# A change to a kernel

A Trainium2 kernel in Tile for eight cores. Each change is traced through the code before it is run; then its result is given, and at the end why.

## The inputs

From the reference program:

~~~python
D_MODEL = 1024
BATCH = 1
SEQ = 512
DEPTH = 1
D_MIX = D_MODEL
D_HG = D_MIX // 2
HG_HEAD_DIM = 128
HG_HEADS = D_HG // HG_HEAD_DIM
D_RG = D_MIX - D_HG
RG_BLOCKS = 8
RG_BLOCK_DIM = D_RG // RG_BLOCKS
RG_CONV_W = 4
RG_CONV_LEFT = RG_CONV_W // 2
RG_C = 8.0
D_FF = 2816
CHUNK = 64
EPS = 1e-6
N_MOD = 9
IN_COLS = 5 * D_HG + 2 * D_RG
kernel_name = "hymba_hgrn2_rglru_macaron_adaln"
~~~

The reference program's inputs, by name, type and shape, before any split over the cores:

~~~text
x: bfloat16 [1, 512, 1024]
c: bfloat16 [1, 1024]
w_ada: bfloat16 [1, 1024, 9216]
b_ada: bfloat16 [1, 9216]
ffn1_norm: bfloat16 [1, 1024]
ffn1_w1: bfloat16 [1, 1024, 2816]
ffn1_w3: bfloat16 [1, 1024, 2816]
ffn1_w2: bfloat16 [1, 2816, 1024]
mix_norm: bfloat16 [1, 1024]
w_in: bfloat16 [1, 1024, 3584]
hg_lb_fwd: bfloat16 [2, 512]
hg_lb_bwd: bfloat16 [2, 512]
hg_out_norm: bfloat16 [1, 128]
rg_conv_w: bfloat16 [1, 4, 512]
rg_conv_b: bfloat16 [1, 512]
rg_wa_fwd: bfloat16 [1, 8, 64, 64]
rg_ba_fwd: bfloat16 [1, 512]
rg_wx_fwd: bfloat16 [1, 8, 64, 64]
rg_bx_fwd: bfloat16 [1, 512]
rg_lam_fwd: bfloat16 [1, 512]
rg_wa_bwd: bfloat16 [1, 8, 64, 64]
rg_ba_bwd: bfloat16 [1, 512]
rg_wx_bwd: bfloat16 [1, 8, 64, 64]
rg_bx_bwd: bfloat16 [1, 512]
rg_lam_bwd: bfloat16 [1, 512]
w_out: bfloat16 [1, 1024, 1024]
ffn2_norm: bfloat16 [1, 1024]
ffn2_w1: bfloat16 [1, 1024, 2816]
ffn2_w3: bfloat16 [1, 1024, 2816]
ffn2_w2: bfloat16 [1, 2816, 1024]
final_norm: bfloat16 [1024]
~~~

## The kernel

This version passes the check below.

~~~python
import numpy as np
import ml_dtypes
from concourse import mybir
import concourse.bass as bass
F32 = mybir.dt.float32
BF = mybir.dt.bfloat16
U8 = mybir.dt.uint8
AF = mybir.ActivationFunctionType
OP = mybir.AluOpType
ET = mybir.EngineType
G8 = [list(range(8))]
EPS = 1e-6
W8 = ("core_a", "core_b", "hbm")
NPBF = ml_dtypes.bfloat16
LV = 7
LNEXP = "natural_log_exp_and_others"
EXPTH = "exp_and_others"
SILUSET = "silu_and_others"
def input_shard_spec():
    s = {
        "ffn1_w1": (None, None, W8), "ffn1_w3": (None, None, W8), "ffn1_w2": (None, W8, None),
        "ffn2_w1": (None, None, W8), "ffn2_w3": (None, None, W8), "ffn2_w2": (None, W8, None),
        "rg_conv_w": (None, None, W8), "rg_conv_b": (None, W8),
    }
    for d in ("fwd", "bwd"):
        s["rg_wa_" + d] = (None, W8, None, None)
        s["rg_wx_" + d] = (None, W8, None, None)
        s["rg_ba_" + d] = (None, W8)
        s["rg_bx_" + d] = (None, W8)
        s["rg_lam_" + d] = (None, W8)
    return s
def _tables():
    i = np.arange(128)
    u, t = i[:, None], i[None, :]
    X = u ^ t
    fl, ms = [], []
    s64, t64 = (i % 64)[:, None], np.arange(64)[None, :]
    X64 = s64 ^ t64
    for d in (0, 1):
        le = (u <= t) if d == 0 else (u >= t)
        cols = []
        for lv in range(LV):
            m = 1 << lv
            bit = ((t & m) != 0) ^ bool(d)
            cols.append((X < m) & (le == bit))
        cols.append(le)
        cols.append(~le)
        e = np.arange(64)
        for a in (0, 1):
            pl = np.zeros((128, 128), np.float32)
            pl[e + 64 * a, e + 64 * d] = 0.5
            cols.append(pl)
        cols.append((i // 64 == 1 - d)[:, None])
        fl.append(np.concatenate([c.astype(np.float32) for c in cols], 1))
        mk = [X64 == 0]
        for lv in range(LV - 1):
            m = 1 << lv
            strict = (s64 < t64) if d == 0 else (s64 > t64)
            mk.append((X64 >= m) & (X64 < 2 * m) & strict)
        mk.append(np.broadcast_to((i < 64)[:, None] if d == 0 else (i >= 64)[:, None], (128, 64)))
        ms.append(np.concatenate([c.astype(np.uint8) for c in mk], 1))
    return np.stack(fl).astype(NPBF), np.stack(ms)
def _static():
    i = np.arange(128)
    ident = (i[:, None] == i[None, :]).astype(np.float32)
    dup = ((i[:, None] % 64) == (i[None, :] % 64)).astype(np.float32)
    return np.concatenate([ident, dup, np.ones((128, 128), np.float32)], 1).astype(NPBF)
def kernel(tc, ins, outs):
    with tc.manual_schedule(engines={ET.Activation, ET.PE, ET.DVE, ET.SP, ET.Pool}):
        _body(tc, ins, outs)
def _body(tc, ins, outs):
    nc = tc.nc
    V, S, P, T, Q = nc.vector, nc.scalar, nc.gpsimd, nc.tensor, nc.sync
    out = outs[0]
    tabs_np, mask_np = _tables()
    ntab = tabs_np.shape[2]
    tabs_d = nc.inline_tensor(tabs_np, name="tabs")
    mask_d = nc.inline_tensor(mask_np, name="msk")
    stat_d = nc.inline_tensor(_static(), name="stat")
    with (
        tc.sbuf_pool(name="sb", bufs=1) as sb,
        tc.sbuf_pool(name="wk", bufs=2) as wk,
        tc.psum_pool(name="psp", bufs=3) as psp,
        tc.psum_pool(name="pse", bufs=2) as pse,
        tc.psum_pool(name="pss", bufs=2) as pss_,
        tc.psum_pool(name="ps1", bufs=1) as ps1,
    ):
        ring = [0]
        def psum(name="p", dt=F32, shape=(128, 512), pool=None):
            if pool is None:
                pool = (psp, pse, pss_, psp, pse, pss_, psp)[ring[0] % 7]
                ring[0] += 1
            return pool.tile(list(shape), dt, name=name, tag="p")
        def warm(n, rhs, pool=None):
            d = psum("pw", pool=pool) if pool else ps1.tile([128, 512], F32, name="po")
            for _ in range(n):
                T.matmul(d[:], lhsT=rhs[:, 0:128], rhs=rhs, start=True, stop=True)
        kp = lambda ap: ap.rearrange("(k p) c -> p k c", p=128)
        rows = lambda ap: ap.rearrange("(j p) -> j p", p=128)
        zer = sb.tile([128, 512], BF, name="zer")
        st1 = sb.tile([32, 128], BF, name="st1")
        st2 = sb.tile([64, 128], BF, name="st2")
        V.memset(st1[:], 0.0)
        V.memset(zer[:], 0.0)
        V.memset(st2[:], 0.0)
        stat = sb.tile([128, 384], BF, name="stat")
        ident, dup, ones = stat[:, 0:128], stat[:, 128:256], stat[:, 256:384]
        x_sb = sb.tile([128, 4, 1024], BF, name="x_sb", tag="hev2")
        for j in range(4):
            Q.dma_start(out=x_sb[:, j, :], in_=ins["x"][0, j * 128:(j + 1) * 128, :])
        S.dma_start(out=stat[:], in_=stat_d[:, :])
        S.dma_start(out=st1[0:8, :], in_=rows(ins["c"][0]))
        S.dma_start(out=st1[8:16, :], in_=rows(ins["ffn1_norm"][0]))
        pid = Q.partition_id()
        head = pid // 2
        dr = pid % 2
        Q.dma_start(out=st1[16:18, :], in_=rows(ins["b_ada"][0, bass.ds(pid * 256, 256)]))
        wadaA = sb.tile([128, 8, 256], BF, name="wadaA")
        Q.dma_start(out=wadaA[:], in_=kp(ins["w_ada"][0])[:, :, bass.ds(pid * 256, 256)])
        xo = sb.tile([64, 1024], BF, name="xo")
        w1, w3, w2 = [None, None], [None, None], [None, None]
        def load_ffn(n, gate=None):
            f = "ffn%d_" % (n + 1)
            w1[n] = sb.tile([128, 8, 352], BF, name=f + "w1", tag="w1")
            w3[n] = sb.tile([128, 8, 352], BF, name=f + "w3", tag="w3")
            w2[n] = sb.tile([128, 3, 1024], BF, name=f + "w2", tag="w2")
            if gate is not None:
                for w in (w1[n], w3[n], w2[n]):
                    V.tensor_copy(w[0:1, 0, 0:1], gate)
            r1, r3 = kp(ins[f + "w1"][0]), kp(ins[f + "w3"][0])
            for k in (slice(0, 4), slice(4, 8)):
                if n == 0 and k.start:
                    yield
                Q.dma_start(out=w1[n][:, k, :], in_=r1[:, k, :])
                Q.dma_start(out=w3[n][:, k, :], in_=r3[:, k, :])
            Q.dma_start(out=w2[n][:, 0:2, :], in_=kp(ins[f + "w2"][0, 0:256]))
            Q.dma_start(out=w2[n][0:96, 2, :], in_=ins[f + "w2"][0, 256:352])
        loads1 = load_ffn(0)
        next(loads1)
        Q.dma_start(out=st2[0:7, :], in_=rows(ins["b_ada"][0, bass.ds(pid * 896 + 2048, 896)]))
        Q.dma_start(out=st2[33:35, :], in_=ins["hg_lb_fwd"][:, bass.ds(head * 128, 128)])
        Q.dma_start(out=st2[35:37, :], in_=ins["hg_lb_bwd"][:, bass.ds(head * 128, 128)])
        gates = [(P if j == 2 or i == 0 and j == 1 else Q, st2[37 + j:38 + j, 64 * i:64 * i + 64], ins["rg_%s_%s" % (nm, d)][0:1, :])
                 for i, d in enumerate(("fwd", "bwd")) for j, nm in enumerate(("ba", "bx", "lam"))]
        for eng, o, i in gates:
            if eng is Q:
                Q.dma_start(out=o, in_=i)
        pool_small = [(o, i) for eng, o, i in gates if eng is P]
        mhalf = sb.tile([128, 2], F32, name="mhalf")
        epst = sb.tile([128, 2], F32, name="epst")
        P.memset(mhalf[:, 0:1], -0.5)
        P.memset(mhalf[:, 1:2], -1.0)
        P.memset(epst[:, 0:1], EPS)
        P.memset(epst[:, 1:2], 1e-18)
        P.dma_start(out=st2[8:16, :], in_=rows(ins["mix_norm"][0]))
        P.dma_start(out=st2[16:24, :], in_=rows(ins["ffn2_norm"][0]))
        P.dma_start(out=st2[24:32, :], in_=rows(ins["final_norm"]))
        P.dma_start(out=st2[32:33, :], in_=ins["hg_out_norm"][0:1, :])
        for a in (0, 64):
            P.dma_start(out=st2[40:44, a:a + 64], in_=ins["rg_conv_w"][0])
            P.dma_start(out=st2[44:45, a:a + 64], in_=ins["rg_conv_b"][0:1, :])
        def mods_mm(w, ntile, name):
            pm = psum("pm" + name)
            for j in range(ntile):
                for k in range(8):
                    T.matmul(pm[:, j:j + 1], lhsT=w[:, k, j * 128:(j + 1) * 128], rhs=cs[:, k:k + 1],
                             start=(k == 0), stop=(k == 7))
            return pm
        def mods_send(pm, ntile, bias, name):
            mine = sb.tile([128, ntile], F32, name="mm" + name)
            V.tensor_tensor(mine[:], pm[:, 0:ntile], bias, OP.add)
            ev = sb.tile([128, 8, ntile], F32, name="me" + name)
            with tc.collective(replica_groups=G8, shared_outs=[ev[:]], sems=1, stream="m" + name) as cc:
                inc = cc.remote_dma_broadcast_einops(ev[:], mine[:], remote_sem=cc.sems[0], repeat="R p f -> S p R f")
                cc.wait_inc(cc.sems[0], inc, acquire=[ev[:]])
            return mine, ev[:].rearrange("p r j -> p (r j)")
        ssq = sb.tile([128, 4], F32, name="ssq")
        mse = sb.tile([128, 4], F32, name="mse")
        rst = sb.tile([128, 4], F32, name="rst")
        xT = sb.tile([128, 8, 512], BF, name="xT", tag="fe")
        def square(j):
            scr = wk.tile([128, 1024], BF, name="scr")
            xj = x_sb[:, j, :]
            if j != 1:
                S.activation(scr[:], xj, AF.Square, accum_out=ssq[:, j:j + 1])
            else:
                V.scalar_tensor_tensor(scr[:], xj, 1.0, xj, OP.mult, OP.mult, accum_out=ssq[:, j:j + 1])
        def rstd(j):
            V.tensor_scalar(mse[:, j:j + 1], ssq[:, j:j + 1], 1.0 / 1024, EPS, OP.mult, OP.add)
            P.tensor_tensor(rst[:, j:j + 1], mse[:, j:j + 1], mhalf[:, 0:1], OP.pow)
            if j != 1:
                o, i = pool_small.pop()
                P.dma_start(out=o, in_=i)
        def scale(j):
            xj = x_sb[:, j, :]
            V.tensor_scalar(xj, xj, rst[:, j:j + 1], None, OP.mult)
        def turn(j):
            pt = psum("pt%d" % j, BF, (128, 8, 128))
            for k in range(8):
                T.transpose(pt[:, k, :], x_sb[:, j, k * 128:(k + 1) * 128], ident)
            return pt
        def place(j, pt, a, b, eng):
            eng(xT[:, a:b, j * 128:(j + 1) * 128], pt[:, a:b, :])
        S.preload_act_table_set(SILUSET)
        warm(8, zer[:])
        square(0)
        rstd(0)
        square(1)
        p1 = psum("pst1", BF, (128, 32))
        T.transpose(p1[:], st1[:], ident[0:32, 0:32])
        rstd(1)
        scale(0)
        v1 = sb.tile([128, 18], F32, name="v1")
        V.tensor_copy(v1[:], p1[:, 0:18])
        cs = sb.tile([128, 8], BF, name="cs")
        square(2)
        S.activation(cs[:], v1[:, 0:8], AF.Silu)
        square(3)
        rstd(2)
        scale(1)
        pt0 = turn(0)
        pt1 = turn(1)
        place(0, pt0, 0, 8, S.copy)
        scale(2)
        rstd(3)
        place(1, pt1, 0, 8, V.tensor_copy)
        scale(3)
        pt2 = turn(2)
        warm(1, zer[:])
        pm = mods_mm(wadaA, 2, "a")
        place(2, pt2, 0, 8, S.copy)
        mineA, evA = mods_send(pm, 2, v1[:, 16:18], "a")
        pt3 = turn(3)
        warm(2, zer[:])
        V.tensor_copy(w1[0][0:1, 4, 0:1], mineA[0:1, 0:1])
        V.tensor_copy(w3[0][0:1, 4, 0:1], mineA[0:1, 0:1])
        place(3, pt3, 0, 8, V.tensor_copy)
        ga1 = sb.tile([128, 8], F32, name="ga1")
        V.scalar_tensor_tensor(ga1[:], evA[:, 8:16], 1.0, v1[:, 8:16], OP.add, OP.mult)
        wa = sb.tile([128, 128], BF, name="wa")
        wx = sb.tile([128, 128], BF, name="wx")
        rxp = sb.tile([128, 516], BF, name="rxp")
        V0 = sb.tile([128, 4, 128], BF, name="V0")
        V1 = sb.tile([128, 4, 128], BF, name="V1")
        f3 = sb.tile([128, 3, 512], BF, name="f3")
        Sin = sb.tile([128, 4, 128], BF, name="Sin")
        for t in (wa, wx, rxp, V0, V1, Sin):
            P.memset(t[:], 0.0)
        P.memset(f3[:, 1, :], 1.0)
        vdr = V.partition_id() % 2
        pdr = P.partition_id() % 2
        for _ in loads1:
            pass
        Q.dma_start(out=xo[:], in_=ins["x"][0, bass.ds(pid * 64, 64), :])
        wadaB = sb.tile([128, 8, 896], BF, name="wadaB", tag="wbig")
        Q.dma_start(out=wadaB[:], in_=kp(ins["w_ada"][0])[:, :, bass.ds(pid * 896 + 2048, 896)])
        win = sb.tile([128, 8, 512], BF, name="win")
        wg = sb.tile([128, 8, 512], BF, name="wg")
        winr = kp(ins["w_in"][0])
        Q.dma_start(out=win[:, :, 128:256], in_=winr[:, :, bass.ds(dr * 512 + head * 128 + 512, 128)])
        Q.dma_start(out=win[:, :, bass.ds(dr * 64 + 384, 64)], in_=winr[:, :, bass.ds(pid * 64 + 3072, 64)])
        Q.dma_start(out=win[:, :, bass.ds(448 - dr * 64, 64)], in_=winr[:, :, bass.ds(pid * 64 + 2560, 64)])
        Q.dma_start(out=win[:, :, 0:128], in_=winr[:, :, bass.ds(head * 128, 128)])
        tabs = sb.tile([128, ntab], BF, name="tabs")
        Q.dma_start(out=tabs[:], in_=tabs_d.rearrange("d p c -> p d c")[:, bass.ds(dr, 1), :].rearrange("p d c -> p (d c)"))
        msk = sb.tile([128, 8, 64], U8, name="msk")
        Q.dma_start(out=msk[:].rearrange("p l t -> p (l t)"), in_=mask_d.rearrange("d p c -> p d c")[:, bass.ds(dr, 1), :].rearrange("p d c -> p (d c)"))
        for tl, nm in ((wa, "wa"), (wx, "wx")):
            Q.dma_start(out=tl[0:64, 0:64], in_=ins["rg_%s_fwd" % nm][0, 0])
            Q.dma_start(out=tl[64:128, 64:128], in_=ins["rg_%s_bwd" % nm][0, 0])
        Q.dma_start(out=win[:, :, 256:384], in_=winr[:, :, bass.ds(head * 128 + 1536, 128)])
        h1 = sb.tile([128, 8, 512], BF, name="h1", tag="hev")
        for k in range(8):
            if k % 3 == 1:
                S.activation(h1[:, k, :], xT[:, k, :], AF.Identity, scale=ga1[:, k:k + 1], bias=evA[:, k:k + 1])
            else:
                V.tensor_scalar(h1[:, k, :], xT[:, k, :], ga1[:, k:k + 1], evA[:, k:k + 1], OP.mult, OP.add)
        MT = [(0, 128), (128, 128), (256, 96)]
        FORD = [0, 4, 1, 5, 2, 6, 3, 7]
        PC = [(0, 2), (2, 4), (4, 6), (6, 7), (7, 8)]
        def ffn_up(n, rhs, ksplit, mid=None, late=None, after=None):
            hid = sb.tile([128, 3, 512], BF, name="hid%d" % n, tag="hid")
            acc = [(psum("pa"), psum("pb")) for _ in MT]
            def mm(mi, which, k):
                m0, mw = MT[mi]
                w = (w1, w3)[which][n]
                T.matmul(acc[mi][which][0:mw, :], lhsT=w[:, k, m0:m0 + mw], rhs=rhs(k), start=(k == 0), stop=(k == 7))
            for k in range(ksplit):
                for mi in range(3):
                    for which in range(2):
                        mm(mi, which, k)
                if k == 1 and after:
                    after()
            for mi, (m0, mw) in enumerate(MT):
                for which in range(2):
                    for k in range(ksplit, 8):
                        mm(mi, which, k)
                pa, pb = acc[mi]
                sl = wk.tile([128, 512], BF, name="sl")
                if late is None:
                    S.activation(sl[0:mw], pa[0:mw, :], AF.Silu)
                    V.tensor_tensor(hid[0:mw, mi, :], sl[0:mw], pb[0:mw, :], OP.mult)
                else:
                    rsb, bias = late
                    za = wk.tile([128, 512], F32, name="za")
                    V.tensor_tensor(za[0:mw], pa[0:mw, :], rsb[0:mw], OP.mult)
                    S.activation(sl[0:mw], za[0:mw], AF.Silu, bias=bias[0:mw, mi:mi + 1])
                    zb = wk.tile([128, 512], BF, name="zb")
                    V.tensor_tensor(zb[0:mw], pb[0:mw, :], rsb[0:mw], OP.mult)
                    V.scalar_tensor_tensor(hid[0:mw, mi, :], zb[0:mw], bias[0:mw, 3 + mi:4 + mi], sl[0:mw], OP.add, OP.mult)
                if mi == 1 and mid is not None:
                    mid()
            return hid
        def residual(xold, sums, gate, ga, name, send, lag=2, last=False, filler=None, defer=None, sel=slice):
            xnew = sb.tile([128, 8, 64], F32, name="x" + name, tag="xres" + name[-1])
            xg = sb.tile([128, 8, 64], BF, name="xg" + name, tag="xg")
            sq = wk.tile([128, 8, 2, 64] if last else [128, 8, 64], BF, name="sq%d" % last)
            pss = ps1.tile([128, 1 if last else 64], F32, name="po")
            def ss(a, b):
                for d in range(a, b):
                    if last:
                        T.matmul(pss[:], lhsT=sq[:, d].rearrange("p e t -> p (e t)"), rhs=ones[:, 0:1],
                                 start=(d == 0), stop=(d == 7))
                    else:
                        T.matmul(pss[:], lhsT=ones, rhs=sq[:, d, :], start=(d == 0), stop=(d == 7))
            def turn_out(c):
                pt = psum("pfin", BF, (128, 128))
                for h in range(2):
                    T.transpose(pt[h * 64:h * 64 + 64, :], xg[:, c + 4 * h, :], ident)
                S.copy(fin[:, c * 128:c * 128 + 128], pt[:])
                send(c)
            if last:
                fin = send.fin
            late = []
            for a, b, pr in sums:
                if len(late) >= lag:
                    ss(*late.pop(0))
                late.append((a, b))
                ds = sel(a, b)
                if gate is None:
                    V.tensor_tensor(xnew[:, ds, :], pr[:].rearrange("p (d t) -> p d t", t=64), xold[:, ds, :], OP.add)
                else:
                    for d in range(a, b):
                        V.scalar_tensor_tensor(xnew[:, d, :], pr[:, (d - a) * 64:(d - a + 1) * 64], gate[:, d:d + 1],
                                               xold[:, d, :], OP.mult, OP.add)
                xin = xnew[:, ds, :]
                if last:
                    xin = xin.unsqueeze(2).broadcast_to([128, b - a, 2, 64])
                S.activation(sq[:, a:b], xin, AF.Square)
                V.tensor_tensor(xg[:, ds, :], xnew[:, ds, :], ga[:, ds].unsqueeze(2).broadcast_to([128, b - a, 64]), OP.mult)
                if not last:
                    send(xg, a, b)
            n = 1 if last else 64
            def end():
                if filler:
                    filler[1]()
                if last:
                    turn_out(0)
                for ab in late:
                    ss(*ab)
                r = norm(n)
                return r
            rr = None if last else sb.tile([128, 1, 64], BF, name="rr" + name)
            def norm(n):
                ms = wk.tile([128, n], F32, name="ms%d" % n)
                S.activation(ms[:], pss[:], AF.Ln, scale=1.0 / 1024, bias=epst[:, 0:1])
                if last:
                    rs = sb.tile([128, 1], F32, name="rs" + name)
                    S.activation(rs[:], ms[:], AF.Exp, scale=-0.5)
                    for c in range(1, 4):
                        turn_out(c)
                    return rs
                S.activation(rr[:, 0, :], ms[:], AF.Exp, scale=-0.5)
                send(rr, None, None)
                if filler:
                    filler[2]()
                return xnew, xg, rr
            if defer is not None:
                defer.append(end)
                return xnew, xg, rr
            return end()
        class Gather:
            def __init__(self, name, pieces, tag):
                self.ev = sb.tile([128, 8, 8, 64], BF, name="hev" + name, tag=tag)
                self.er = sb.tile([128, 1, 8, 64], BF, name="her" + name)
                self.pieces, self.incs = pieces, []
                self.outs = [self.ev[:], self.er[:]]
                self.n = len(pieces) + 1
            def start(self, cc, sems):
                self.cc, self.sems = cc, sems
            def send(self, t, a, b):
                dst = self.er[:] if a is None else self.ev[:, a:b]
                src = t[:] if a is None else t[:, a:b, :]
                inc = self.cc.remote_dma_broadcast_einops(dst, src, remote_sem=self.sems[len(self.incs)],
                                                          repeat="R p d t -> S p d R t")
                self.incs.append((inc, dst))
            @property
            def hv(self):
                return self.ev[:].rearrange("p d r t -> p d (r t)")
            def finish(self, part=slice(None)):
                for s_, (inc, dst) in list(zip(self.sems, self.incs))[part]:
                    self.cc.wait_inc(s_, inc, acquire=[dst])
                f = lambda ap: ap.rearrange("p d r t -> p d (r t)")
                return f(self.ev[:]), f(self.er[:])
        def ffn_out(n, hid, xold, gate, ga, name, before=None, filler=None, gat=None):
            if before:
                before()
            rcv = [sb.tile([128, 8, b - a, 64], BF, name="yrcv%d%d" % (n, a), tag="yrcv%d" % a) for a, b in PC]
            snd = [sb.tile([128, b - a, 512], BF, name="ysnd%d%d" % (n, a), tag="ysnd%d" % a) for a, b in PC]
            order = range(8) if gat else FORD
            sel = slice if gat else lambda a, b: slice(FORD[a], FORD[b - 1] + 1, 4 if b > a + 1 else 1)
            if gat is None:
                fin = sb.tile([128, 512], BF, name="fin")
                fe = sb.tile([128, 8, 512], BF, name="fe", tag="fe")
                fr = sb.tile([128, 8, 1], F32, name="fr")
            more = gat.outs if gat else [fe[:], fr[:]]
            nmore = gat.n if gat else 5
            with tc.collective(replica_groups=G8, shared_outs=[r[:] for r in rcv] + more, sems=len(PC) + nmore, stream="y") as cc:
                incs = []
                pys = {}
                if gat:
                    gat.start(cc, cc.sems[len(PC):])
                def mm(dt, k):
                    if dt not in pys:
                        pys[dt] = psum("py")
                    mw = MT[k][1]
                    T.matmul(pys[dt][:], lhsT=w2[n][0:mw, k, dt * 128:(dt + 1) * 128], rhs=hid[0:mw, k, :],
                             start=(k == 0), stop=(k == 2))
                for dt in order[0:3]:
                    mm(dt, 0)
                    mm(dt, 1)
                for q, (a, b) in enumerate(PC):
                    for i in range(a, b):
                        dt = order[i]
                        for k in range(2 if i < 3 else 0, 3):
                            mm(dt, k)
                        py, to, sc_ = pys[dt], snd[q][:, i - a, :], gate[:, dt:dt + 1]
                        if i in (2, 4, 6, 7):
                            S.activation(to, py[:], AF.Copy, scale=sc_)
                        else:
                            V.tensor_scalar(to, py[:], sc_, None, OP.mult)
                    incs.append(cc.remote_dma_broadcast_einops(rcv[q][:], snd[q][:], remote_sem=cc.sems[q],
                                                               rearrange="R p d (S t) -> S p R d t"))
                for q in range(len(PC)):
                    cc.wait_inc(cc.sems[q], incs[q], acquire=[rcv[q][:]])
                def sums():
                    for q, (a, b) in enumerate(PC):
                        pr = psum("pr", F32, (128, (b - a) * 64), pool=pss_ if gat else None)
                        if gat and q >= 2:
                            filler[0](q - 2)
                        for r in range(8):
                            T.matmul(pr[:], lhsT=ident, rhs=rcv[q][:, r].rearrange("p d t -> p (d t)"), start=(r == 0), stop=(r == 7))
                        yield a, b, pr
                if gat:
                    xnew, xg, rr = residual(xold, sums(), None, ga, name, gat.send, filler=filler)
                    return (xnew, xg, rr) + gat.finish(slice(1, None))
                sems, fincs = cc.sems[len(PC):], []
                def fsend(c):
                    cs_ = slice(c * 128, c * 128 + 128)
                    fincs.append((cc.remote_dma_broadcast_einops(fe[:, :, cs_], fin[:, cs_], remote_sem=sems[len(fincs)],
                                                                 repeat="R p f -> S p R f"), fe[:, :, cs_]))
                fsend.fin = fin
                rs = residual(xold, sums(), None, ga, name, fsend, lag=3, last=True, sel=sel)
                fincs.append((cc.remote_dma_broadcast_einops(fr[:], rs[:], remote_sem=sems[4], repeat="R p f -> S p R f"), fr[:]))
                for s_, (inc, dst) in zip(sems, fincs):
                    cc.wait_inc(s_, inc, acquire=[dst])
                return fe, fr
        v2 = sb.tile([128, 45], F32, name="v2")
        xcur = sb.tile([128, 8, 64], F32, name="x0T", tag="xres0")
        hb = sb.tile([128, 2], F32, name="hb")
        gnh = sb.tile([128, 1], F32, name="gnh")
        lbd = sb.tile([128, 2], F32, name="lbd")
        cdiag = sb.tile([128, 4, 128], BF, name="cdiag")
        tb = lambda i, n=1: tabs[:, i * 128:(i + n) * 128]
        def mid():
            p2 = psum("pst2", BF, (128, 64))
            T.transpose(p2[:], st2[:], ident[0:64, 0:64])
            V.tensor_copy(v2[:], p2[:, 0:45])
            pxo = psum("pxo", BF, (128, 512))
            for k in range(8):
                T.transpose(pxo[:, k * 64:(k + 1) * 64], xo[:, k * 128:(k + 1) * 128], ident[0:64, 0:64])
            V.tensor_copy(xcur[:].rearrange("p d t -> p (d t)"), pxo[:])
            V.tensor_scalar(hb[:], v2[:, 37:39], 0.5, None, OP.mult)
            V.tensor_scalar(gnh[:], v2[:, 32:33], 0.5, None, OP.mult)
            V.tensor_tensor(lbd[:], v2[:, 33:36:2], v2[:, 34:37:2], OP.subtract)
        hid = ffn_up(0, lambda k: h1[:, k, :], 4, mid)
        pm = mods_mm(wadaB, 7, "b")
        _, evB = mods_send(pm, 7, v2[:, 0:7], "b")
        nlam = sb.tile([128, 1], F32, name="nlam")
        S.activation(nlam[:], v2[:, 39:40], AF.Softplus, scale=-1.0)
        S.preload_act_table_set(LNEXP)
        lbe_ = sb.tile([128, 2], F32, name="lbe_")
        S.activation(lbe_[:], lbd[:], AF.Exp)
        lbs = sb.tile([128, 2], F32, name="lbs")
        lb = sb.tile([128, 1], F32, name="lb")
        c2 = sb.tile([128, 2], F32, name="c2")
        nc4 = sb.tile([128, 1], F32, name="nc4")
        hsn = sb.tile([128, 2], F32, name="hsn")
        gm = sb.tile([128, 4, 8], F32, name="gm")
        rxm = sb.tile([128, 1], F32, name="rxm")
        cwm = sb.tile([128, 4], F32, name="cwm")
        def before_sums():
            V.tensor_scalar(gm[:, 3, :], evB[:, 0:8], 0.5, None, OP.mult)
            V.scalar_tensor_tensor(gm[:, 0, :], evB[:, 16:24], 1.0, v2[:, 8:16], OP.add, OP.mult)
            V.tensor_copy(sh23[:, 0, :], evB[:, 8:16])
        def params():
            V.tensor_scalar(lbe_[:], lbe_[:], 1.0, None, OP.add)
            V.reciprocal(lbs[:], lbe_[:])
            V.tensor_copy(lb[:], lbs[:, bass.ds(vdr, 1)])
            V.tensor_scalar(c2[:, 0:1], lb[:], -0.5, 0.5, OP.mult, OP.add)
            V.tensor_scalar(c2[:, 1:2], lb[:], -0.25, 0.25, OP.mult, OP.add)
            V.tensor_scalar(nc4[:], lb[:], 0.25, -0.25, OP.mult, OP.add)
            V.tensor_copy(rxm[:], tabs[:, 1408:1409])
            V.tensor_scalar(cwm[:], v2[:, 40:44], rxm[:], None, OP.mult)
            for j in range(4):
                V.tensor_scalar(cdiag[:, j, :], dup, cwm[:, j:j + 1], None, OP.mult)
        def params2():
            V.tensor_scalar(hsn[:, 0:1], nlam[:, 0:1], -4.0, None, OP.mult)
            V.tensor_scalar(hsn[:, 1:2], nlam[:, 0:1], 4.0, None, OP.mult)
            V.scalar_tensor_tensor(gm[:, 1, :], evB[:, 40:48], 1.0, v2[:, 16:24], OP.add, OP.mult)
            V.tensor_scalar(gm[:, 2, :], evB[:, 48:56], 0.5, None, OP.mult)
            V.tensor_copy(sh23[:, 1, :], evB[:, 32:40])
        sh23 = sb.tile([128, 2, 8], BF, name="sh23")
        brow = sb.tile([1, 128], BF, name="brow")
        fb = sb.tile([128, 3], F32, name="fb")
        pfb = [None]
        PJ = [("pf", 128), ("prg", 384), ("pq", 0)]
        def shift_mm(i):
            if pfb[0] is None:
                pfb[0] = psum("pfb", F32, (128, 3), pool=pse)
            c0 = PJ[i][1]
            for k in range(8):
                T.matmul(pfb[0][:, i:i + 1], lhsT=win[:, k, c0:c0 + 128], rhs=sh23[:, 0, k:k + 1], start=(k == 0), stop=(k == 7))
        pjs = {}
        def pj(i, k):
            nm, c0 = PJ[i]
            if i not in pjs:
                pjs[i] = psum(nm, pool=psp)
            T.matmul(pjs[i][:], lhsT=win[:, k, c0:c0 + 128], rhs=g2.hv[:, k, :], start=(k == 0), stop=(k == 7))
        def early():
            g2.finish(slice(0, 1))
            for i in range(3):
                pj(i, 0)
        def late_ops():
            V.tensor_scalar(fb[:, 0:1], pfb[0][:, 0:1], 0.5, None, OP.mult)
            V.tensor_copy(fb[:, 1:3], pfb[0][:, 1:3])
            params()
            params2()
        g2 = Gather("2", PC, "hev")
        xcur, xg, rr, hv, er = ffn_out(0, hid, xcur, gm[:, 3, :], gm[:, 0, :], "1", before_sums, (shift_mm, early, late_ops), g2)
        RS = er[:, 0, :]
        SGt = sb.tile([1, 512], BF, name="SGt")
        SG = SGt[:]
        P.tensor_tensor(SG, er[0:1, 0, :], mhalf[0:1, 1:2].broadcast_to([1, 512]), OP.pow)
        S.preload_act_table_set(EXPTH)
        ho = sb.tile([128, 8, 64], BF, name="ho")
        V.tensor_tensor(ho[:], xg[:], rr[:, 0:1, :].broadcast_to([128, 8, 64]), OP.mult)
        V.tensor_tensor(ho[:], ho[:], sh23[:, 0, :].unsqueeze(2).broadcast_to([128, 8, 64]), OP.add)
        wout = sb.tile([128, 8, 1024], BF, name="wout", tag="wbig")
        def proj(c0, name):
            pp = psum(name)
            for k in range(8):
                T.matmul(pp[:], lhsT=win[:, k, c0:c0 + 128], rhs=hv[:, k, :], start=(k == 0), stop=(k == 7))
            return pp
        flat = lambda t: t[:].rearrange("p c v -> p (c v)")
        osnd = [sb.tile([128, 512], BF, name="osnd%d" % i) for i in range(2)]
        rc = [sb.tile([128, 8, 64], BF, name="orcv%d" % i) for i in range(2)]
        g3 = Gather("3", [(0, 2), (2, 4), (4, 6), (6, 8)], "hev2")
        with tc.collective(replica_groups=G8, shared_outs=[r[:] for r in rc] + g3.outs, sems=2 + g3.n, stream="o") as cc:
            incs = {}
            g3.start(cc, cc.sems[2:])
            def send(i):
                incs[i] = cc.remote_dma_broadcast_einops(rc[i][:], osnd[i][:], remote_sem=cc.sems[i],
                                                         rearrange="R p (S t) -> S p R t")
            def expo(lv):
                pe = psum("pe", pool=pse)
                for c in range(4):
                    T.matmul(pe[:, c * 128:(c + 1) * 128], lhsT=lg[:, c, :], rhs=tb(lv), start=True, stop=True)
                E = sb.tile([128, 512], BF, name="E%d" % lv)
                S.activation(E[:], pe[:], AF.Exp)
                return E
            def scores(get_k, get_q, cross):
                pS = psum("pS", F32, (128, 256), pool=pss_)
                for c in range(4):
                    for h in range(2):
                        g = 1 - h if cross else h
                        ks = slice(c * 128 + h * 64, c * 128 + h * 64 + 64)
                        qs = slice(c * 128 + g * 64, c * 128 + g * 64 + 64)
                        T.matmul(pS[h * 64:(h + 1) * 64, c * 64:(c + 1) * 64], lhsT=get_k[:, ks], rhs=get_q[:, qs],
                                 start=True, stop=True)
                return pS
            mb = lambda i: msk[:, i, :].unsqueeze(1).broadcast_to([128, 4, 64])
            p3 = lambda p: p[:].rearrange("p (c t) -> p c t", t=64)
            qk = sb.tile([128, 3, 512], BF, name="qk")
            qT, kT = qk[:, 0, :], qk[:, 1, :]
            A = sb.tile([128, 2, 4, 64], BF, name="A")
            EE, MM, SS = {}, {}, {}
            def mk(lv, eng=V, dr_=None):
                m = 1 << lv
                MM[lv] = sb.tile([128, 512], BF, name="M%d" % lv)
                win2 = lambda t: t[:].rearrange("p a t -> p (a t)")[:, bass.ds((1 - (vdr if dr_ is None else dr_)) * 512, 1024)]
                for h in range(2):
                    v = lambda t: t.rearrange("p (b h i) -> p b h i", h=2, i=m)[:, :, h, :]
                    half = slice(h * 512, (h + 1) * 512)
                    e = EE[lv][:] if lv else win2(f3)[:, half]
                    eng.tensor_tensor(v(MM[lv][:]), v(e), v(win2(qk)[:, half]), OP.mult)
            def sc(lv):
                SS[lv] = scores(MM[lv], MM[lv], lv == 6)
            def put(lv):
                if lv == 6:
                    V.tensor_tensor(A[:, 1], p3(SS[lv]), mb(7), OP.mult)
                else:
                    V.copy_predicated(A[:, 0], mb(lv + 1), p3(SS[lv]))
            for k in range(1, 8):
                pj(0, k)
            for k in range(1, 8):
                pj(1, k)
            for k in range(1, 8):
                pj(2, k)
            pf, prg, pq = pjs[0], pjs[1], pjs[2]
            pbv = psum("pbv", F32, (1, 128), pool=pse)
            for k in range(8):
                T.matmul(pbv[:], lhsT=sh23[:, 0, k:k + 1], rhs=win[:, k, 256:384], start=(k == 0), stop=(k == 7))
            S.copy(brow[:], pbv[:])
            pv = ps1.tile([128, 512], F32, name="po")
            def values(c):
                for k in range(8):
                    T.matmul(pv[:, c * 128:(c + 1) * 128], lhsT=hv[:, k, c * 128:(c + 1) * 128], rhs=win[:, k, 256:384],
                             start=(k == 0), stop=False)
                T.matmul(pv[:, c * 128:(c + 1) * 128], lhsT=SG[:, c * 128:(c + 1) * 128], rhs=brow[:], start=False, stop=True)
            values(0)
            zf = sb.tile([128, 512], F32, name="zf", tag="t1")
            V.tensor_tensor(zf[:], pf[:], RS, OP.mult)
            fth = sb.tile([128, 512], F32, name="fth", tag="t2")
            S.activation(fth[:], zf[:], AF.Tanh, scale=0.5, bias=fb[:, 0:1])
            V.tensor_copy(wg[0:1, 0, 0:1], er[0:1, 0, 0:1])
            V.tensor_copy(wout[0:1, 0, 0:1], er[0:1, 0, 0:1])
            Q.dma_start(out=wg[:], in_=winr[:, :, 2048:2560])
            Q.dma_start(out=wout[:], in_=kp(ins["w_out"][0]))
            for _ in load_ffn(1, gate=er[0:1, 0, 0:1]):
                pass
            S.preload_act_table_set(LNEXP)
            f1 = sb.tile([128, 512], F32, name="f1")
            V.tensor_scalar(f1[:], fth[:], 1.0, 1e-18, OP.add, OP.max)
            lgT = sb.tile([128, 512], BF, name="lgT")
            S.activation(lgT[:], f1[:], AF.Ln, scale=c2[:, 0:1], bias=lb[:])
            S.preload_act_table_set(EXPTH)
            V.tensor_scalar(kT, fth[:], nc4[:], c2[:, 1:2], OP.mult, OP.add)
            V.tensor_tensor(kT, kT, RS, OP.mult)
            P.tensor_scalar(f3[:, 0, :], f1[:], c2[:, 0:1], lb[:], OP.mult, OP.add)
            P.tensor_copy(f3[:, 2, :], f3[:, 0, :])
            zr = sb.tile([128, 512], BF, name="zr")
            V.tensor_tensor(zr[:], prg[:], RS, OP.mult)
            V.tensor_scalar(rxp[:, 2:514], zr[:], fb[:, 1:2], None, OP.add)
            zq = sb.tile([128, 512], BF, name="zq")
            V.tensor_tensor(zq[:], pq[:], RS, OP.mult)
            V.tensor_scalar(zq[:], zq[:], fb[:, 2:3], None, OP.add)
            gx2 = sb.tile([128, 512], F32, name="gx2")
            gx = rxp[:, 2:514]
            P.tensor_tensor(gx2[:], gx, gx, OP.mult)
            P.tensor_scalar(gx2[:], gx2[:], 0.044715, 1.0, OP.mult, OP.add)
            P.tensor_tensor(gx2[:], gx2[:], gx, OP.mult)
            qth = sb.tile([128, 512], BF, name="qth")
            S.activation(qth[:], zq[:], AF.Tanh, scale=0.5)
            plg = psum("plg", BF, (128, 512), pool=psp)
            for j in range(4):
                T.transpose(plg[:, j * 128:(j + 1) * 128], lgT[:, j * 128:(j + 1) * 128], ident)
            lg = sb.tile([128, 4, 128], BF, name="lg")
            V.tensor_copy(flat(lg), plg[:])
            pc = psum("pc", pool=psp)
            for j in range(4):
                T.matmul(pc[:], lhsT=cdiag[:, j, :], rhs=rxp[:, j:j + 512], start=(j == 0), stop=(j == 3))
            xc = sb.tile([128, 512], BF, name="xc")
            V.tensor_scalar(xc[0:64, :], pc[0:64, :], v2[0:64, 44:45], None, OP.add)
            V.tensor_scalar(xc[64:128, ::-1], pc[64:128, :], v2[64:128, 44:45], None, OP.add)
            V.scalar_tensor_tensor(qk[:, 0, :], qth[:], 1.0, zq[:], OP.add, OP.mult)
            EE[6] = expo(6)
            EE[5] = expo(5)
            values(1)
            V.tensor_copy(qk[:, 2, :], qk[:, 0, :])
            mk(0, P, pdr)
            mk(6)
            EE[4] = expo(4)
            EE[3] = expo(3)
            values(2)
            pr_ = psum("pr_", pool=psp)
            T.matmul(pr_[:], lhsT=wa[:], rhs=xc[:], start=True, stop=True)
            pi_ = psum("pi_", pool=psp)
            T.matmul(pi_[:], lhsT=wx[:], rhs=xc[:], start=True, stop=True)
            S0 = scores(kT, qT, False)
            V.tensor_tensor(A[:, 0], p3(S0), mb(0), OP.mult)
            mk(5)
            sc(6)
            values(3)
            put(6)
            mk(4)
            tr = sb.tile([128, 512], F32, name="tr", tag="t2")
            S.activation(tr[:], pr_[:], AF.Tanh, scale=0.5, bias=hb[:, 0:1])
            ti = sb.tile([128, 512], BF, name="ti")
            S.activation(ti[:], pi_[:], AF.Tanh, scale=0.5, bias=hb[:, 1:2])
            ix = sb.tile([128, 512], BF, name="ix")
            P.tensor_scalar(ix[:], ti[:], 1.0, None, OP.add)
            P.tensor_tensor(ix[:], ix[:], xc[:], OP.mult)
            sc(0)
            put(0)
            EE[2] = expo(2)
            sc(5)
            put(5)
            mk(3)
            aa = sb.tile([128, 512], F32, name="aa")
            S.activation(aa[:], tr[:], AF.Exp, scale=hsn[:, 0:1], bias=hsn[:, 0:1])
            a2 = sb.tile([128, 512], F32, name="a2")
            P.tensor_tensor(a2[:], aa[:], aa[:], OP.mult)
            th_ = sb.tile([128, 512], F32, name="th_")
            S.activation(th_[:], tr[:], AF.Tanh, scale=hsn[:, 1:2], bias=hsn[:, 1:2])
            EE[1] = expo(1)
            sc(4)
            put(4)
            mk(2)
            pR = psum("pR", pool=psp)
            T.matmul(pR[:], lhsT=tb(8), rhs=flat(lg), start=True, stop=True)
            eR = sb.tile([128, 512], BF, name="eR")
            S.activation(eR[:], pR[:], AF.Exp)
            EC = expo(7)
            Qh = sb.tile([128, 512], BF, name="Qh")
            P.tensor_tensor(Qh[:], EC[:], qT, OP.mult)
            sc(3)
            put(3)
            mk(1)
            S.copy(V0[0:64].rearrange("p c v -> p (c v)"), pv[0:64, :])
            S.copy(V1[64:128].rearrange("p c v -> p (c v)"), pv[64:128, :])
            pk = psum("pk", BF, (128, 512), pool=psp)
            for j in range(4):
                T.transpose(pk[:, j * 128:(j + 1) * 128], kT[:, j * 128:(j + 1) * 128], ident)
            kh = sb.tile([128, 4, 128], BF, name="kh")
            V.tensor_tensor(flat(kh), eR[:], pk[:], OP.mult)
            sc(2)
            put(2)
            pD = ps1.tile([128, 4], F32, name="po")
            for c in range(4):
                T.matmul(pD[:, c:c + 1], lhsT=lg[:, c, :], rhs=ones[:, 0:1], start=True, stop=True)
            D = sb.tile([128, 4], F32, name="D")
            S.activation(D[:], pD[:], AF.Exp)
            gth = sb.tile([128, 512], F32, name="gth", tag="t1")
            S.activation(gth[:], gx2[:], AF.Tanh, scale=0.7978845608028654)
            gel = sb.tile([128, 512], BF, name="gel")
            P.tensor_scalar(gth[:], gth[:], 1.0, None, OP.add)
            P.tensor_tensor(gel[:], gth[:], gx, OP.mult)
            pU = psum("pU", pool=psp)
            for c in range(4):
                T.matmul(pU[:, c * 128:(c + 1) * 128], lhsT=kh[:, c, :], rhs=V0[:, c, :], start=True, stop=False)
                T.matmul(pU[:, c * 128:(c + 1) * 128], lhsT=kh[:, c, :], rhs=V1[:, c, :], start=False, stop=True)
            pU3 = pU[:].rearrange("p (c v) -> p c v", v=128)
            phys = [vdr * (3 - 2 * i) + i for i in range(4)]
            Sst = sb.tile([128, 3, 128], F32, name="Sst")
            sc(1)
            put(1)
            V.scalar_tensor_tensor(a2[:], a2[:], 1.0, th_[:], OP.add, OP.mult)
            V.tensor_copy(Sst[:, 0:1, :], pU3[:, bass.ds(phys[0], 1), :])
            for i in range(1, 4):
                V.tensor_copy(Sin[:, bass.ds(phys[i], 1), :], Sst[:, i - 1:i, :])
                if i < 3:
                    V.scalar_tensor_tensor(Sst[:, i, :], Sst[:, i - 1, :], D[:, bass.ds(phys[i], 1)],
                                           pU3[:, bass.ds(phys[i], 1), :].rearrange("p c v -> p (c v)"), OP.mult, OP.add)
            pgo = psum("pgo", F32, (128, 256), pool=psp)
            for h in range(4):
                for k in range(8):
                    T.matmul(pgo[:, h * 64:(h + 1) * 64], lhsT=wg[:, k, h * 128:(h + 1) * 128], rhs=ho[:, k, :],
                             start=(k == 0), stop=(k == 7))
            gth2 = sb.tile([128, 256], F32, name="gth2")
            S.activation(gth2[:], pgo[:], AF.Tanh, scale=0.5)
            S.preload_act_table_set(LNEXP)
            S.activation(a2[:], a2[:], AF.Ln, scale=0.25, bias=epst[:, 1:2])
            sq_ = sb.tile([128, 512], BF, name="sq_")
            S.activation(sq_[:], a2[:], AF.Exp, scale=0.5)
            po = ps1.tile([128, 512], F32, name="po")
            for c in range(4):
                c0 = c * 128
                t0, t1 = slice(c0, c0 + 64), slice(c0 + 64, c0 + 128)
                T.matmul(po[:, c0:c0 + 128], lhsT=Sin[:, c, :], rhs=Qh[:, c0:c0 + 128], start=True, stop=False)
                T.matmul(po[:, t0], lhsT=V0[:, c, :], rhs=A[:, 0, c, :], start=False, stop=False)
                T.matmul(po[:, t0], lhsT=V1[:, c, :], rhs=A[:, 1, c, :], start=False, stop=False)
                T.matmul(po[:, t1], lhsT=V1[:, c, :], rhs=A[:, 0, c, :], start=False, stop=False)
                T.matmul(po[:, t1], lhsT=V0[:, c, :], rhs=A[:, 1, c, :], start=False, stop=True)
            V.tensor_copy(osnd[0][:], po[:])
            send(0)
            pb3 = psum("pb3", F32, (128, 6), pool=pse)
            for w in range(2):
                for mi, (m0, mw) in enumerate(MT):
                    for k in range(8):
                        T.matmul(pb3[0:mw, w * 3 + mi:w * 3 + mi + 1], lhsT=(w1, w3)[w][1][:, k, m0:m0 + mw], rhs=sh23[:, 1, k:k + 1],
                                 start=(k == 0), stop=(k == 7))
            sg = sb.tile([128, 4, 64], F32, name="sg")
            V.scalar_tensor_tensor(sg[:].rearrange("p h t -> p (h t)"), gth2[:], 1.0, pgo[:], OP.add, OP.mult)
            V.tensor_scalar(sg[:], sg[:], gnh[:], None, OP.mult)
            uu = sb.tile([128, 512], BF, name="uu")
            V.tensor_tensor(uu[:], sq_[:], ix[:], OP.mult)
            hh = sb.tile([128, 512], BF, name="hh")
            V.tensor_tensor_scan(hh[:], aa[:], uu[:], 0.0, OP.mult, OP.add)
            ph = psum("ph", pool=psp)
            T.matmul(ph[:], lhsT=tb(9), rhs=hh[:], start=True, stop=False)
            T.matmul(ph[:], lhsT=tb(10), rhs=hh[:, ::-1], start=False, stop=True)
            r5 = [r[:].rearrange("p (h e) t -> p h e t", e=2) for r in rc]
            om = sb.tile([128, 2, 4, 64], BF, name="om")
            cc.wait_inc(cc.sems[0], incs[0], acquire=[rc[0][:]])
            V.tensor_tensor(om[:, 0], r5[0][:, :, 0, :], r5[0][:, :, 1, :], OP.add)
            so = sb.tile([128, 4, 64], BF, name="so")
            S.activation(so[:], om[:, 0], AF.Square)
            V.tensor_tensor(osnd[1][:], gel[:], ph[:], OP.mult)
            send(1)
            V.tensor_tensor(sg[:], sg[:], om[:, 0], OP.mult)
            pso = psum("pso", F32, (128, 256), pool=psp)
            T.matmul(pso[:], lhsT=ones, rhs=so[:].rearrange("p h t -> p (h t)"), start=True, stop=True)
            mo = sb.tile([128, 256], F32, name="mo")
            S.activation(mo[:], pso[:], AF.Ln, scale=1.0 / 128, bias=epst[:, 0:1])
            ro = sb.tile([128, 256], F32, name="ro")
            S.activation(ro[:], mo[:], AF.Exp, scale=-0.5)
            og = sb.tile([128, 4, 64], BF, name="og")
            V.tensor_tensor(og[:], sg[:], ro[:].rearrange("p (h t) -> p h t", t=64), OP.mult)
            b3 = sb.tile([128, 6], F32, name="b3")
            V.memset(b3[:], 0.0)
            for w in range(2):
                V.tensor_copy(b3[:, w * 3:w * 3 + 2], pb3[:, w * 3:w * 3 + 2])
                V.tensor_copy(b3[0:96, w * 3 + 2:w * 3 + 3], pb3[0:96, w * 3 + 2:w * 3 + 3])
            cc.wait_inc(cc.sems[1], incs[1], acquire=[rc[1][:]])
            V.tensor_tensor(om[:, 1], r5[1][:, :, 0, :], r5[1][:, :, 1, :], OP.add)
            pyo = [psum("pyo", F32, (128, 128)) for _ in range(4)]
            for py in pyo:
                T.matmul(py[:], lhsT=zer[:, 0:128], rhs=zer[:, 0:128], start=True, stop=False)
            def wo(dt, half):
                for k in range(half * 4, half * 4 + 4):
                    r_ = og[:, k, :] if k < 4 else om[:, 1, k - 4, :]
                    T.matmul(pyo[dt // 2][:, dt % 2 * 64:dt % 2 * 64 + 64], lhsT=wout[:, k, dt * 128:(dt + 1) * 128], rhs=r_,
                             start=False, stop=(dt % 2 == 1 and half == 1 and k == 7))
            for dt in range(8):
                wo(dt, 0)
            after = []
            def mix_sums():
                for q in range(4):
                    wo(2 * q, 1)
                    wo(2 * q + 1, 1)
                    yield 2 * q, 2 * q + 2, pyo[q]
            xcur, _, _ = residual(xcur, mix_sums(), evB[:, 24:32], gm[:, 1, :], "2", g3.send, lag=5, defer=after)
            warm(5, zer[:], psp)
            hv3, _ = g3.finish(slice(0, 4))
            def rest():
                after[0]()
                S.preload_act_table_set(SILUSET)
                g3.finish(slice(4, 5))
            hid2 = ffn_up(1, lambda k: hv3[:, k, :], 4, late=(g3.er[:, 0].rearrange("p r t -> p (r t)"), b3), after=rest)
        S.preload_act_table_set(LNEXP)
        fe, fr = ffn_out(1, hid2, xcur, gm[:, 2, :], v2[:, 24:32], "3")
        ov = out[0].rearrange("(r t) (h f) -> h t r f", t=64, h=2)
        for r0, r1 in ((0, 1), (1, 3), (3, 5), (5, 8)):
            for r in range(r0, r1):
                V.tensor_scalar(fe[:, r, :], fe[:, r, :], fr[:, r, :], None, OP.mult)
            Q.dma_start(out=ov[0][:, r0:r1, :], in_=fe[0:64, r0:r1, :])
            S.dma_start(out=ov[1][:, r0:r1, :], in_=fe[64:128, r0:r1, :])
~~~

## The check

Each version is built for the chip and then run in the instruction-level simulator with its race detector on. The run must end, and the outputs must be finite and agree with the reference within bounds. A version can fail by a data race, a semaphore race, a deadlock, NaN or inf, wrong values, a read of memory that it has not written, or a refusal by the build. The simulator fills memory that was never written with NaN and refuses most reads of bytes that still belong to an earlier tile. Tile gives a tile its slot at its first write; tiles of one tag take their slots in the order in which the code first writes them, while other ready work may be reordered; a deadlock over slots is found when the kernel is built.

## Change 1, to the kernel above

~~~diff
--- before.py
+++ after.py
@@ -146,10 +146,9 @@
             if eng is Q:
                 Q.dma_start(out=o, in_=i)
         pool_small = [(o, i) for eng, o, i in gates if eng is P]
-        mhalf = sb.tile([128, 2], F32, name="mhalf")
+        mhalf = sb.tile([128, 1], F32, name="mhalf")
         epst = sb.tile([128, 2], F32, name="epst")
-        P.memset(mhalf[:, 0:1], -0.5)
-        P.memset(mhalf[:, 1:2], -1.0)
+        P.memset(mhalf[:], -0.5)
         P.memset(epst[:, 0:1], EPS)
         P.memset(epst[:, 1:2], 1e-18)
         P.dma_start(out=st2[8:16, :], in_=rows(ins["mix_norm"][0]))
@@ -551,7 +550,6 @@
         RS = er[:, 0, :]
         SGt = sb.tile([1, 512], BF, name="SGt")
         SG = SGt[:]
-        P.tensor_tensor(SG, er[0:1, 0, :], mhalf[0:1, 1:2].broadcast_to([1, 512]), OP.pow)
         S.preload_act_table_set(EXPTH)
         ho = sb.tile([128, 8, 64], BF, name="ho")
         V.tensor_tensor(ho[:], xg[:], rr[:, 0:1, :].broadcast_to([128, 8, 64]), OP.mult)
@@ -621,18 +619,20 @@
             pbv = psum("pbv", F32, (1, 128), pool=pse)
             for k in range(8):
                 T.matmul(pbv[:], lhsT=sh23[:, 0, k:k + 1], rhs=win[:, k, 256:384], start=(k == 0), stop=(k == 7))
-            S.copy(brow[:], pbv[:])
             pv = ps1.tile([128, 512], F32, name="po")
             def values(c):
                 for k in range(8):
                     T.matmul(pv[:, c * 128:(c + 1) * 128], lhsT=hv[:, k, c * 128:(c + 1) * 128], rhs=win[:, k, 256:384],
                              start=(k == 0), stop=False)
                 T.matmul(pv[:, c * 128:(c + 1) * 128], lhsT=SG[:, c * 128:(c + 1) * 128], rhs=brow[:], start=False, stop=True)
-            values(0)
             zf = sb.tile([128, 512], F32, name="zf", tag="t1")
             V.tensor_tensor(zf[:], pf[:], RS, OP.mult)
             fth = sb.tile([128, 512], F32, name="fth", tag="t2")
             S.activation(fth[:], zf[:], AF.Tanh, scale=0.5, bias=fb[:, 0:1])
+            S.copy(brow[:], pbv[:])
+            values(0)
+            with nc.allow_low_precision(reason="operand of a bf16 matmul"):
+                V.reciprocal(SG, er[0:1, 0, :])
             V.tensor_copy(wg[0:1, 0, 0:1], er[0:1, 0, 0:1])
             V.tensor_copy(wout[0:1, 0, 0:1], er[0:1, 0, 0:1])
             Q.dma_start(out=wg[:], in_=winr[:, :, 2048:2560])
~~~

### Trace

1. The diff, hunk by hunk.
 - Hunk 1: `mhalf` shrinks from `[128, 2]` to `[128, 1]`; one memset of -0.5 remains and the -1.0 column goes.
 - Hunk 2: the Pool `pow` that wrote `SG` (a `[1, 512]` BF view of `SGt`, own tag, pool `sb`, bufs 1) is removed.
 - Hunk 3: `S.copy(brow[:], pbv[:])` and `values(0)` move below the Tanh that writes `fth`; after them `V.reciprocal(SG, er[0:1, 0, :])` is added under `allow_low_precision`. Buffers touched: `brow`, `pbv` (pool `pse`), `pv` (tag `po`, pool `ps1`), `SG`, `er`.

2. `mhalf`. Does any reader still want column 1? The only other reader is `P.tensor_tensor(rst[:, j:j + 1], mse[:, j:j + 1], mhalf[:, 0:1], OP.pow)` in `rstd`. With shape `[128, 1]`, `0:1` is the whole tile, and `P.memset(mhalf[:], -0.5)` writes all of it before `rstd(0)`. The -1.0 column's sole reader is the deleted line. Closed.

3. The moved `S.copy(brow[:], pbv[:])`. The eight `pbv` matmuls still precede it (k = 0 starts, k = 7 stops). It is a ScalarE read of PSUM and a write of `brow`, `[1, 128]` BF in SBUF, both legal. On ScalarE it now stands behind the Tanh on `zf`, which needs `pf` and `RS`. Could that hold a `pse` slot that something earlier needs? `pse` has two bufs; the next takers of it are `expo(6)` and `expo(5)`, coded after the copy. The Tanh depends on `zf`, which comes from VectorE and from `pjs[0]`, whose matmuls precede it on TensorE. Nothing there waits on `pbv`, so no cycle arises.

4. The moved `values(0)`. `pv` takes the single `po` slot after residual's `pss`, which `AF.Ln` has read in `norm`. For c = 0, k runs 0 to 7 into `pv[:, 0:128]`, then a ninth matmul reads `lhsT=SG[:, 0:128]` and `rhs=brow[:]`. `brow` is written by the `S.copy` one line above. `hv` and `win` are as before.

5. Who writes `SG` before that ninth matmul? `SGt = sb.tile([1, 512], BF, name="SGt")` only declares; a tile gets its slot at its first write. Writers of `SGt` or `SG` in the changed file: the deleted Pool `pow` was the first, and the new `V.reciprocal(SG, er[0:1, 0, :])` is the only one left. The code order is `S.copy(brow...)`, `values(0)`, `V.reciprocal(SG, ...)`. The call to `values(0)` is immediate Python, not a generator or deferred closure, so its matmuls are traced before the reciprocal exists. The read of `SG[:, 0:128]` therefore precedes every write of that tile.

6. Could dependency tracking turn this around? Dependencies follow the traced order: the matmul has no earlier writer to wait for, and the later reciprocal becomes a write-after-read that waits for the matmul. So the order is enforced the wrong way, rather than left open; this is no data race. The matmul's weight operand is 256 bytes on partition 0 that no instruction has written under this name. The simulator holds NaN in unwritten memory, or refuses the bytes if they belonged to another tile. Either way the read itself is the first fault, and a NaN in `pv` columns 0:128 would be its consequence.

7. Later trips. `values(1)` stands after `EE[5] = expo(5)`, well past the reciprocal, and reads `SG[:, 128:256]`; `values(2)` and `values(3)` read 256:384 and 384:512. All are written by then. Only c = 0 is caught.

8. The reciprocal itself. VectorE, SBUF in and SBUF out, `[1, 512]` each, one input. `er` was acquired by `gat.finish(slice(1, None))` in `ffn_out` before the return, and `RS` is read by VectorE earlier. The BF output is covered by the `allow_low_precision` block. 1/x matches x to the power -1, so the value is the intended one. Its neighbours, the `zf` multiply and `V.tensor_copy(wg[0:1, 0, 0:1], ...)`, touch other tiles. Legal.

9. Weighing. The shrunken `mhalf`, the later `brow` copy and the new operation all hold. The read of `SG[:, 0:128]` by `values(0)`, ahead of its only writer, is certain on every schedule, because the traced order fixes it. The forecast is a read of memory never written, with NaN in the values of the first chunk as the alternative way it could be reported.

Verdict before the run: it reads memory that it has not written, or goes out of bounds (chance of passing: 3 in 100).

### Result

The version read memory that it had not written, or went out of bounds.

~~~text
concourse.bass_interp.WorkerFailure: Worker process crashed during simulation: 1 (exit code 1), 3 (exit code 1), 4 (exit code 1), 5 (exit code 1), 6 (exit code 1), 7 (exit code 1), 8 (exit code 1)
Worker 1 raised RuntimeError: Attempt to read data for sbuf tensor SGt_698 (id: 86) accessed memory that's uninitialized
(The other workers' errors are in this exception's `raised`, and on stderr.)
~~~

## Trying a fix

Step 5 found it: `SGt_698` in the message is the `[1, 512]` tile `SGt`, whose view `SG` the ninth matmul of `values(0)` reads at columns 0:128 before `V.reciprocal(SG, er[0:1, 0, :])`, its only writer. The repair has to trace the reciprocal ahead of `values(0)`.

~~~diff
--- before.py
+++ after.py
@@ -631,7 +631,7 @@
             S.activation(fth[:], zf[:], AF.Tanh, scale=0.5, bias=fb[:, 0:1])
             S.copy(brow[:], pbv[:])
-            values(0)
             with nc.allow_low_precision(reason="operand of a bf16 matmul"):
                 V.reciprocal(SG, er[0:1, 0, :])
+            values(0)
             V.tensor_copy(wg[0:1, 0, 0:1], er[0:1, 0, 0:1])
             V.tensor_copy(wout[0:1, 0, 0:1], er[0:1, 0, 0:1])
~~~

With the reciprocal first, all 512 elements of `SG` are written before any of the four `values` calls, and the matmul of `values(0)` waits for VectorE. The reciprocal needs only `er`, already acquired, so no cycle arises. The tile keeps its size. What remains is a fault hidden by the first: the BF output of the reciprocal, or its rounding against the old `pow`. Both look harmless, since 1/x is the same value. Chance of passing: 93 in 100.

The patched version passed the check.

The run confirms that coding `V.reciprocal` above `values(0)` ends the uninitialized read, with values within bounds; the patched version was not run on a chip. The patch cures the fault and gives up no part of the change. The ninth matmul of `values(0)` now waits for the reciprocal, as its data needs. Directly after `SG = SGt[:]`, where `er` is already acquired, was, by the code, another place to mend (not run). The shrunken `mhalf` was not tested alone.

## Why change 1 failed

The rule that decides is the check's own: memory must be written before it is read. Before the change the Pool `pow` stood directly after `SG = SGt[:]`, well above `values(0)`. A chip would be harmed too (not run): by the code, the first 128 tokens' bias term would be formed from whatever bytes lay in that slot, and `pv` feeds the outputs through `V0` and `V1`.

The trace in hindsight. Step 5 decided it: it listed the writers of `SG` and found the sole remaining one below the immediate call to `values(0)`. The result settles step 6's doubt between a refusal and NaN: the checker stopped on uninitialized memory. Step 6's "256 bytes on partition 0" recounts to 128 BF elements of 2 bytes, which holds, and so does step 2's sole other reader of `mhalf`, the `pow` in `rstd`. One clause of step 8 is false as worded: the `zf` multiply and the `wg` copy do not touch only other tiles, since both read `er`, as the reciprocal does. They write other tiles, and these VectorE reads of one SBUF tile do not conflict, so its finding that the reciprocal is legal stands; the patched version, which keeps that instruction, passed.

To carry over. When a change moves, removes or replaces a writer of a tile, find the first instruction that reads the bytes it wrote, looking inside helper functions at the place where they are called, and check that a write of those bytes is coded above it.
